# A change to a kernel

A Trainium2 kernel in Tile. Each change is traced through the code before it is run; then its result is given, and at the end why.

## The inputs

From the reference program:

~~~python
D_MODEL = 1024
BATCH = 1
SEQ = 1024
DEPTH = 1
N_META = 16
CHUNK = 128
PAD = CHUNK - N_META
HEAD_DIM = 64
SB_HEADS = 4
SB_W = SB_HEADS * HEAD_DIM
SSD_HEADS = 8
SSD_W = SSD_HEADS * HEAD_DIM
SSD_GROUPS = 2
SSD_STATE = 128
SSD_CONV = 4
SSD_CONV_DIM = SSD_W + 2 * SSD_GROUPS * SSD_STATE
HG_HEADS = 4
HG_DK = 64
HG_DV = 64
HG_W = HG_HEADS * HG_DV
D_MIX = SB_W + SSD_W + HG_W
D_FF = 4 * D_MODEL
EPS = 1e-6
TINY = 1e-30
IN_SIZES = (SB_W, SB_W, SB_W,
            SSD_W, SSD_W, SSD_GROUPS * SSD_STATE, SSD_GROUPS * SSD_STATE, SSD_HEADS,
            HG_HEADS * HG_DK, HG_HEADS * HG_DK, HG_W, HG_W)
D_IN = 3 * SB_W + 2 * SSD_W + 2 * SSD_GROUPS * SSD_STATE + SSD_HEADS + 2 * HG_HEADS * HG_DK + 2 * HG_W
kernel_name = 'hymba_sb_ssd_hgrn2_block'
_first_inputs = setup_inputs
_narrow_inputs = setup_inputs
~~~

The reference program's inputs, by name, type and shape:

~~~text
x: float32 [1, 1024, 1024]
meta_tokens: float32 [16, 1024]
hg_lb_logits: float32 [1, 256]
norm_mix_w: float32 [1, 1024]
w_in: float32 [1, 1024, 3336]
sb_q_norm: float32 [1, 64]
sb_k_norm: float32 [1, 64]
sb_out_norm: float32 [1, 4, 64]
ssd_conv_w: float32 [1, 4, 1024]
ssd_conv_b: float32 [1, 1024]
ssd_dt_bias: float32 [1, 8]
ssd_A_log: float32 [1, 8]
ssd_D: float32 [1, 8]
ssd_norm_w: float32 [1, 2, 256]
hg_out_norm: float32 [1, 4, 64]
w_out: float32 [1, 1024, 1024]
norm_mlp_w: float32 [1, 1024]
w_up: float32 [1, 1024, 4096]
w_down: float32 [1, 4096, 1024]
~~~

## The kernel

This version passes the check below. Parts that the changes do not touch are left out, as marked.

~~~python
from contextlib import ExitStack
import concourse.bass as bass
import concourse.tile as tile
from concourse import mybir
from concourse.masks import make_identity
from concourse._compat import with_exitstack
F32 = mybir.dt.float32
F32R = mybir.dt.float32r
BF16 = mybir.dt.bfloat16
U8 = mybir.dt.uint8
AF = mybir.ActivationFunctionType
ALU = mybir.AluOpType
P = 128
D = 1024
KC = D // P
SEQ = 1024
NT = SEQ // P
NM = 16
L = SEQ + NM
G3 = L + 16
# ... lines 21 to 26 stand in the diff
C_QK = 0
C_V = 512
C_Z = 768
C_X = 1280
C_DT = 2304
C_Q = 2312
C_F = 2568
C_I = 2824
NV = 264
PIECES = ((0, NM + 2 * P), (NM + 2 * P, 3 * P), (NM + 5 * P, 3 * P))
LEVELS = (1, 2, 4, 8, 16, 32, 64)
MIXK = (0, 1, 6, 7, 2, 3, 4, 5)
TILES = [(0, NM)] + [(NM + i * P, P) for i in range(NT)]
ITR = (7, 0)
PRE = (24, 16, 24, 14, 22, 28)
# ... lines 42 to 48 stand in the diff
def outer(ap, shape):
    return ap.rearrange("p (o n) -> p o n", o=1).broadcast_to(shape)
@with_exitstack
def tile_hybrid_block(
    ctx: ExitStack,
    tc: tile.TileContext,
    x, meta, norm_mix_w, w_in, sb_q_norm, sb_k_norm, sb_out_norm,
    conv_w, conv_b, dt_bias, a_log, ssd_d, ssd_norm_w, hg_out_norm,
# ... lines 57 to 68 stand in the diff
        return i
    def queue(i):
        if fixed[0] and last[0] is not None:
            behind(i, last[0])
        last[0] = i
        return i
    def mm(*a, **k):
        return queue(nc.tensor.matmul(*a, **k))
    def tr(*a, **k):
# ... lines 78 to 83 stand in the diff
        cnt[0] += 1
        return pool.tile([P] + list(shape), dt, tag=tag, bufs=BUFS[tag], name=f"{tag}_{cnt[0]}")
    def const(shape, name, dt=F32):
        return pool.tile([P] + list(shape), dt, tag=name, bufs=1, name=name)
    def ps(tag):
        cnt[0] += 1
        return psp.tile([P, 512], F32, tag=tag, bufs=PBUFS[tag], name=f"{tag}_{cnt[0]}")
    def dram(shape, name):
        return drp.tile(list(shape), F32, name=name)
    w_in, w_out, w_up, w_down = w_in[0], w_out[0], w_up[0], w_down[0]
    xf, outf = x[0], out[0]
    dr_x = dram([8, P, L], "dr_x")
    dr_qf = dram([2, P, L], "dr_qf")
    dr_f = dram([2, P, L], "dr_f")
    dr_k = dram([2, P, L], "dr_k")
    dr_z = dram([SEQ, 512], "dr_z")
# ... lines 100 to 105 stand in the diff
        if lastcp[0] is not None:
            behind(i, lastcp[0])
    def rms_r(ss, m, n):
        G.tensor_scalar(ss[:m, :n], ss[:m, :n], 1.0, EPS, ALU.mult, ALU.add)
        rms_last[0] = G.tensor_tensor(ss[:m, :n], ss[:m, :n], mhalf[:m, :n], op=ALU.pow)
    rms_last = [None]
    def rms_tile(tag="rr"):
        return sb([8], tag)
    def gemm_steps(dst, lhs, rhs, ks=range(KC)):
        ops = [(k, a, b) for k in ks for a, b in ((0, 0), (0, 1), (1, 0))]
        for j, (k, a, b) in enumerate(ops):
            mm(dst, lhsT=lhs(k, a), rhs=rhs(k, b), start=(j == 0), stop=(j == len(ops) - 1))
            yield
    def run(steps):
        for _ in steps:
            pass
    def take(steps, n):
        for _ in range(n):
            if next(steps, True):
                break
    def gemm(*args, **kw):
        for _ in gemm_steps(*args, **kw):
            pass
    xts, wvs = {}, []
    def load_x(i):
        xt = sb([G3], "g3")[:, 0:D]
        SY.dma_start(xt[:TILES[i][1]], meta if i == 0 else xf[(i - 1) * P:i * P, :])
        xts[i] = xt
    def stage_wv(q):
        st = sb([512], "st" if q < 3 else "a4").rearrange("p (k n) -> p k n", n=256)
        SY.dma_start(st, w_in[q * 256:(q + 1) * 256, C_V:C_V + 256].rearrange("(k p) n -> p k n", p=P))
        wvs.extend([st[:, 0, :], st[:, 1, :]])
    rows = sb([512], "a3")
# ... lines 139 to 144 left out
    wdt = sb([72], "sm")[:, 0:64].rearrange("p (k n) -> p k n", n=8)
# ... lines 146 to 157 left out
    ident = const([P], "ident")
# ... lines 159 to 161 left out
    nwt = const([3, KC], "nwt")
    pt = ps("pa")
    tr(pt[:, 0:8], rows[0:8, 0:P], ident[0:8, 0:8])
    V.tensor_copy(nwt[:, 0, :], pt[:, 0:8])
# ... lines 166 to 168 left out
    rowsel = sb([512], "igt")[:, 0:P]
    mi = const([2, P], "mi", F32R)
    identr, smask = mi[:, 0], mi[:, 1]
    wqk = const([64], "wqk")
    dbc = const([4, 8], "dbc")[:, 0:3]
    cwb = const([8, 5], "cwb")
    def more_constants():
# ... lines 176 to 182 stand in the diff
            SY.dma_start(dbc[:, j, :], src.broadcast_to([P, 8]))
        pt = ps("pa")
        tr(pt[:, 0:24], rows[0:24, 0:P], ident[0:24, 0:24])
        V.tensor_copy(nwt[:, 1:3, :], pt[:, 8:24].rearrange("p (a k) -> p a k", k=KC))
        pt = ps("pa")
        for f in range(8):
            tr(pt[:, 5 * f:5 * f + 5], crow[0:5, f * P:(f + 1) * P], ident[0:5, 0:5])
        V.tensor_copy(cwb, pt[:, 0:40].rearrange("p (a k) -> p a k", k=5))
        V.tensor_copy(identr, ident)
        V.tensor_copy(ident4.rearrange("p (h t) -> p h t", t=P), outer(ident, [P, 4, P]))
# ... lines 193 to 195 left out
        V.scalar_tensor_tensor(wqk, wqk, 0.125, wk_[:, 0:64], ALU.mult, ALU.mult)
    def masks():
        G.memset(rowsel, 0.0)
        G.affine_select(rowsel, rowsel, pattern=[[0, P]], base=-127, channel_multiplier=1,
                        compare_op=ALU.not_equal, fill=1.0)
        tmp = sb([512], "a1")
# ... lines 202 to 205 left out
        hm = sb([7, 64], "a2")
# ... lines 207 to 215 left out
    hT = [[sb([4, L], "g1", F32R) for _ in range(2)] for _ in range(2)]
    def hx(k, a, c0, n):
        return hT[k // 4][a][:, k % 4, c0:c0 + n]
    def load_cols(c0, w):
        w.extend(sb([KC, 512], "g2", F32R) for _ in range(2))
        for k in range(KC):
            st = sb([512], "st")
# ... lines 223 to 225 left out
    xns = {}
    def in_norm(i):
        m = TILES[i][1]
        xt = xts[i]
        xn = sb([K4], "k4")[:, 0:D]
        r = rms_tile()
        after(A.activation(xn[:m], xt[:m], AF.Square, scale=D ** -0.5, accum_out=r[:m, 0:1]))
        rms_r(r, m, 1)
        V.tensor_scalar(xn[:m], xt[:m], r[:m, 0:1], None, ALU.mult)
        xns[i] = xn
    def in_tr(i, q):
        col, m = TILES[i]
        pt = ps("pa")
        for j in range(4):
            k = 4 * q + j
            tr(pt[:, j * P:j * P + m], xns[i][:m, k * P:(k + 1) * P], ident[:m, :m])
        src = pt.rearrange("p (k t) -> p k t", t=P)[:, :, 0:m]
        hi, lo = hT[q][0][:, :, col:col + m], hT[q][1][:, :, col:col + m]
        urgent[0] = A.copy(hi, src)
        V.tensor_tensor(lo, src, hi, op=ALU.subtract)
# ... lines 246 to 252 stand in the diff
        G.memset(t, 0.0)
    wv = [sb([KC, NV], t, F32R) for t in ("wsA", "wsB")]
    vt = [None, None]
    order = [1, 2, 0, 3, 4, 5, 6, 7, 8]
    wq = []
    def in_gemm(n, i):
        m = TILES[i][1]
        pv = ps(("mq", "pc")[n % 2])
        yield from tok_steps(pv[:m, :NV], i, wv, 0, NV)
        if i:
            j = (i - 1) // 4
            if vt[j] is None:
                vt[j] = sb([G3], "g3")[:, 0:D].rearrange("p (a b) -> p a b", b=256)
            A.copy(vt[j][:, (i - 1) % 4, :], pv[:m, 0:256])
# ... lines 267 to 272 left out
    fixed[0] = True
# ... lines 274 to 305 left out
    def decays():
        V.tensor_tensor(dtt, dtt, b9(dbc[:, 0, :]), op=ALU.add)
        e = sb([9, 8], "sm")
        V.scalar_tensor_tensor(e, dtt, -1.0, dtt, ALU.mult, ALU.max)
        A.activation(e, e, AF.Exp, scale=-1.0)
        u1 = sb([9, 8], "sm")
        V.tensor_scalar(u1, e, 1.0, None, ALU.add)
        lg = sb([9, 8], "sm")
        A.activation(lg, u1, AF.Ln)
        er = sb([9, 8], "sm")
        V.scalar_tensor_tensor(er, u1, -1.0, e, ALU.add, ALU.subtract)
        V.reciprocal(u1, u1)
        V.tensor_tensor(er, er, u1, op=ALU.mult)
        V.tensor_tensor(lg, lg, er, op=ALU.subtract)
        V.scalar_tensor_tensor(dtt, dtt, 0.0, lg, ALU.max, ALU.add)
        an = sb([8], "rr")
        A.activation(an, dbc[:, 1, :], AF.Exp)
        gt = sb([9, 8], "sm")
        V.scalar_tensor_tensor(gt, dtt, -1.0, b9(an), ALU.mult, ALU.mult)
        A.activation(gt, gt, AF.Exp)
        gz = sb([G3], "g3")
        gs = sb([G3], "g3")
        G.memset(gs[0:8], 0.0)
        V.memset(gz[0:8, L:L + 1], 0.0)
        for g0 in range(0, 9, 3):
            yield
            pt = ps("pa")
# ... lines 333 to 338 left out
            else:
                col = TILES[g0][0]
# ... lines 341 to 345 left out
        cw = sb([K4], "k4")
# ... lines 347 to 354 left out
        pt = ps("pa")
        for i, (col, m) in enumerate(TILES):
# ... lines 357 to 361 left out
        pt = ps("pa")
# ... lines 363 to 366 left out
    def load_blk(c0):
        w = sb([KC * NV], "wsA" if nblk[0] % 2 == 0 else "wsB", F32R)
# ... lines 369 to 371 left out
        for q in range(2):
            st = sb([512], "st").rearrange("p (k n) -> p k n", n=P)
# ... lines 374 to 381 left out
    def conv_piece(f, w, j):
        c0, n = PIECES[j]
        pu = ps("mf")[:, :n]
        yield from feat_steps(pu, w, c0, n)
        u = sb([CU], "cu")
# ... lines 387 to 393 left out
        a = sb([3 * P], "ca")[:, 0:n]
# ... lines 395 to 402 left out
    def fq_piece(p, wf, wq_, j):
        c0, n = PIECES[j]
        pf = ps("mf")[:, :n]
        yield from feat_steps(pf, wf, c0, n)
        fg = sb([3 * P], "ca")[:, 0:n]
        kg = sb([CU], "cu")[:, 0:n]
        A.activation(fg, pf, AF.Sigmoid)
        A.activation(kg, pf, AF.Sigmoid, scale=-1.0)
# ... lines 411 to 413 left out
        pq = ps("mf")[:, :n]
        yield from feat_steps(pq, wq_, c0, n)
        q = sb([CU], "cu")[:, 0:n]
        A.activation(q, pq, AF.Sigmoid)
        V.tensor_tensor(q, pq, q, op=ALU.mult)
        G.tensor_mul(fg, fg, q)
# ... lines 420 to 424 left out
        lateral.append((nfill[0], p, kg, i0, o0, ni))
    def fq_dots():
        _, p, kg, i0, o0, ni = lateral.pop(0)
        pd = ps("pa")
        for i in range(ni):
# ... lines 430 to 436 stand in the diff
        V.reduce_sum(r[:m, :nh], nf[:m, :nh], axis=mybir.AxisListType.X)
        rms_r(r, m, nh)
        V.tensor_tensor(nf[:m, :nh], sv, inner(r[:m, :nh], [m, nh, 64]), op=ALU.mult)
        return nf
    def stack(src, m, tag, bank):
        hl = sb([4, 2, 64], tag, F32R)
        A.copy(hl[:m, :, 0, :], src)
        V.tensor_tensor(hl[:m, :, 1, :], src, hl[:m, :, 0, :], op=ALU.subtract)
        pt = ps(bank)
        hf = hl.bitcast(F32)
        for h in range(4):
            tr(pt[:, h * P:h * P + m], hf[:m, h].rearrange("p a d -> p (a d)"), ident[:m, :m])
        return pt
    kT = [sb([G3], "g3", F32R) for _ in range(4)]
# ... lines 451 to 454 left out
        pq = ps("mq" if i else "pc")
# ... lines 456 to 462 left out
    def prep_b(i):
        col, m = TILES[i]
        nf = nfs[i]
        pt = stack(nf[:m, 4:8] if i else nf[:m, 0:4], m, "a3", "pc")
# ... lines 467 to 470 left out
        pt = stack(nf[:, 0:4], m, "a2", "mq")
        qh = sb([512], "a4" if i % 2 else "qb", F32R)
        ql = sb([512], "a5" if i % 2 else "f4", F32R)
# ... lines 474 to 479 left out
    def scores(i, h):
# ... lines 481 to 486 left out
        kp = sb([G3 if tag == "g3" else K4], tag)
        sg = sb([G3 if tag == "g3" else K4], tag)
        for j in range(npc):
            c0, c1 = cuts[j], cuts[j + 1]
            pz = ps("pa")
            last = j == npc - 1
# ... lines 493 to 505 left out
    def values(i, h, po, ahead):
        sg = sgs.pop((i, h))
        for g0 in range(0, i, 4):
            grp = range(g0, min(i, g0 + 4))
            pw = ps("pb")
            for j in grp:
                tr(pw[:, (j - g0) * P:(j - g0 + 1) * P], sg[:, NM + j * P:NM + (j + 1) * P], ident)
            wT = sb([512], "wT")
# ... lines 514 to 522 left out
        for _ in ahead:
            fill(HGAP)
        if h == 3:
            pw = ps("pb")
            tr(pw[:, 0:P], wm[i % 2].rearrange("p h s -> p (h s)"), ident)
            wT = sb([512], "wT")
            urgent[0] = A.copy(wT[:, 0:P], pw[:, 0:P])
            fill(VGAP)
            mm(po[:, 0:256], lhsT=wT[:, 0:P], rhs=vmb, start=False, stop=True)
    def z_tile(i):
        pz = ps("mf")
        yield from tok_steps(pz, i, wz, 0, 512)
        zs = sb([512], "igt")
        A.activation(zs, pz, AF.Sigmoid)
        V.tensor_tensor(zs, pz, zs, op=ALU.mult)
        SY.dma_start(dr_z[(i - 1) * P:i * P, :], zs)
    im, wz = [None], []
    def ig_steps(i, w):
# ... lines 541 to 547 stand in the diff
        yield from gemm_steps(pz, lambda k, a: hx(k, a, col, P), lambda k, a: w[a][k])
        zs = sb([512], "st")
        A.copy(zs[:, 0:256], pz[:, 0:256])
        A.activation(zs[:, 256:512], pz[:, 256:512], AF.Sigmoid)
        V.tensor_tensor(zs[:, 256:512], pz[:, 256:512], zs[:, 256:512], op=ALU.mult)
        SY.dma_start(dr_ig[(i - 1) * P:i * P, :], zs)
# ... lines 554 to 556 left out
    def under(steps, loads, first=0, gap=8):
        for n, _ in enumerate(steps):
            if n >= first and (n - first) % gap == 0:
                next(loads, None)
            yield
# ... lines 562 to 583 left out
    def load_wi():
        for k in range(KC):
# ... lines 586 to 588 left out
                wk = [sb([G3], "g3", F32R)[:, 0:D].rearrange("p (k n) -> p k n", n=512) for _ in range(2)]
            for a in range(2):
                wi[a].append(wk[a][:, k % 2, :])
            st = sb([512], "st")
# ... lines 593 to 616 left out
    fixed[0] = True
# ... lines 618 to 653 left out
            po = ps("pc")
# ... lines 655 to 661 left out
    KORDER = (4, 5, 6, 7, 0, 1, 2, 3)
    def load_wo(q):
        if q == 0:
            w = [sb([KC, 512], "g2", F32R) for _ in range(2)]
        else:
            w = [sb([4 * L], "g1", F32R)[:, 0:4096].rearrange("p (k n) -> p k n", n=512) for _ in range(2)]
        wo.append(w)
        sts = []
        if q == 1:
            for k in KORDER[::2]:
                st = sb([G3], "g3")[:, 0:D].rearrange("p (k n) -> p k n", n=512)
# ... lines 673 to 677 left out
                sts.append(sb([512], "st"))
# ... lines 679 to 682 left out
    sst = const([512], "sst")
    hst = const([2, 2, 64], "mi")
    def ssd_x(xb, m):
        pt = ps("pb")
        for j in range(4):
            tr(pt[:m, j * P:(j + 1) * P], xb[:, j, :m], ident)
        xt = sb([8, 64], "a1")
        A.copy(xt[:m].rearrange("p h d -> p (h d)"), pt[:m])
        return xt
    def ssd_b(xb, m):
        pb = ps("mq")
        for j in range(2):
            tr(pb[:m, j * P:(j + 1) * P], xb[:, 4 + j, :m], ident)
        bt = sb([CU], "cu")
# ... lines 697 to 699 left out
        xd = sb([8, 64], "a2")
        G.tensor_tensor(xd[:m], xt[:m], inner(dtt[:m, c, :], [m, 8, 64]), op=ALU.mult)
        xw = sb([8, 64], "a3")
# ... lines 703 to 705 left out
        pst = ps("mq")
# ... lines 707 to 710 left out
    def hg_levels(qb, kx, f4, S, levels, m):
        for b in levels:
# ... lines 713 to 717 left out
            if qb is not None:
                qv = qb.rearrange("p q (n t b) -> p q n t b", t=2, b=b)
                sv = S.rearrange("p q (n t b) -> p q n t b", t=2, b=b)
                pl = ps("pa")
                for p in range(2):
                    mm(pl[:, p * P:(p + 1) * P], lhsT=kx[:, p, :], rhs=qv[:, 2 * p:2 * p + 2, :, 1, :],
                       start=True, stop=True)
                lq = V.tensor_tensor(qv[:, :, :, 1, :], qv[:, :, :, 1, :],
                                     fv[:, :, :, 0, 0:1].broadcast_to([P, 4, n, b]), op=ALU.mult)
# ... lines 727 to 729 left out
                behind(lastcp[0], lq)
            lastkv[0] = G.tensor_tensor(kv[:, :, :, 0, :], kv[:, :, :, 0, :],
                                        f2[:, :, :, 1, 0:1].broadcast_to([P, 2, n, b]), op=ALU.mult)
            if 2 * b < m or qb is not None:
                G.tensor_tensor(fv[:, :, :, 0, 0], fv[:, :, :, 0, 0], fv[:, :, :, 1, 0], op=ALU.mult)
    def hg_tokens(kx, m):
# ... lines 736 to 742 stand in the diff
        pk = ps("pc")
        for p in range(2):
            mm(pk[:, p * P:(p + 1) * P], lhsT=kt[:m, p * P:(p + 1) * P], rhs=iv[:m, p * P:(p + 1) * P],
               start=True, stop=True)
        return pk.rearrange("p (q h d) -> p q h d", q=4, d=64)
    def halves(fn):
        for h in range(2):
            fn(slice(64 * h, 64 * h + 64), h)
    def meta_states(steps):
        xb = sb([K4], "k4")[:, 0:8 * NM].rearrange("p (f t) -> p f t", t=NM)
        SY.dma_start(xb, dr_x[:, :, 0:NM].rearrange("f p t -> p f t"))
        kx = sb([CU], "cu")[:, 0:256].rearrange("p (q t) -> p q t", t=P)
        SY.dma_start(kx[:, :, 0:NM], dr_k[:, :, 0:NM].rearrange("f p t -> p f t"))
        f4 = sb([4, P], "f4")
        for h in range(2):
            SY.dma_start(f4[:, h::2, 0:NM], dr_f[:, :, 0:NM].rearrange("f p t -> p f t"))
        hg_levels(None, kx, f4, None, (1, 2, 4, 8), NM)
        xt, bt = ssd_x(xb, NM), ssd_b(xb, NM)
        _, xw = ssd_scaled(xt, 0, NM)
        take(steps, 12)
        kt = hg_tokens(kx, NM)
        take(steps, 12)
        pst = ssd_state(bt, xw, NM)
        A.copy(sst, pst)
        take(steps, 8)
        pk = hg_kv(kt, im[0], NM)
# ... lines 769 to 775 stand in the diff
        xn = [sb([K4 if t == "k4" else w], t)[:, 0:w] for t in tags]
        r, r2 = rms_tile(), rms_tile()
        for j, t in enumerate(xn):
            after(A.activation(t, hh[:, j * w:(j + 1) * w], AF.Square, scale=D ** -0.5, accum_out=r[:, j:j + 1]))
        if len(xn) > 1:
            G.tensor_tensor(r[:, 0:1], r[:, 0:1], r[:, 1:2], op=ALU.add)
# ... lines 782 to 798 stand in the diff
        t0 = (c - 1) * P
        cs = slice(NM + t0, NM + t0 + P)
        mix = sb([KC * NV], "wsA" if c % 2 else "wsB", F32R)
        mix = mix[:, 0:2 * KC * P].rearrange("p (a k n) -> p a k n", a=2, n=P)
        mixes[c] = mix
        if c <= 2:
            if c == 1:
                hgt[1] = sb([4, P], "qb"), sb([4, P], "f4"), sb([4, P], "a5")
            else:
                qf = sb([G3], "g3")[:, 0:D].rearrange("p (a q t) -> p a q t", a=2, t=P)
                hgt[0] = qf[:, 0], qf[:, 1], sb([4, P], "wT")
            halves(lambda s, h: G.memset(hgt[c % 2][0][s, 1 - h::2, :], 0.0))
            G.memset(hgt[c % 2][2], 0.0)
        qb, f4, S = hgt[c % 2]
        halves(lambda s, h: SY.dma_start(qb[s, h::2, :], dr_qf[:, s, cs].rearrange("f p t -> p f t")))
        kx = sb([CU], "cu")[:, 0:256].rearrange("p (q t) -> p q t", t=P)
        SY.dma_start(kx, dr_k[:, :, cs].rearrange("f p t -> p f t"))
        for h in range(2):
            SY.dma_start(f4[:, h::2, :], dr_f[:, :, cs].rearrange("f p t -> p f t"))
        xb = sb([K4], "k4")[:, 0:D].rearrange("p (f t) -> p f t", t=P)
        SY.dma_start(xb, dr_x[:, :, cs].rearrange("f p t -> p f t"))
        dec = sb([K4], "k4")[:, 0:D].rearrange("p (h t) -> p h t", t=P)
        SY.dma_start(dec, dr_g[:, cs].rearrange("(o h) t -> o h t", o=1).broadcast_to([P, 8, P]))
        ig = sb([512], "igt")
# ... lines 823 to 829 stand in the diff
        y = sb([8, 64], "wT")
        yf = y.rearrange("p h d -> p (h d)")
        ot = sb([3 * P], "ca")[:, 0:256].rearrange("p (h d) -> p h d", d=64)
        for n, b in enumerate(LEVELS):
            hg_levels(qb, kx, f4, S, (b,), P)
            if n <= 1:
                dg = dec[:, 4 * n:4 * n + 4, :].rearrange("p h t -> p (h t)")
                behind(V.tensor_tensor_scan(dg, dg, ident4, 0.0, ALU.mult, ALU.add), lastcp[0])
            if n == 0:
                xt = ssd_x(xb, P)
            elif n == 1:
                bt = ssd_b(xb, P)
            elif n == 2:
                pc = ps("pb")
                for g in range(2):
                    mm(pc[:, g * P:(g + 1) * P], lhsT=xb[:, 4 + g, :], rhs=xb[:, 6 + g, :], start=True, stop=True)
                py = ps("mq")
# ... lines 847 to 852 left out
            elif n in (3, 4):
# ... lines 854 to 856 left out
                if n == 3:
                    behind(G.tensor_tensor(xt, xt, inner(dbc[:, 2, :], [P, 8, 64]), op=ALU.mult), lastkv[0])
                    if nc_:
                        xn = mlp_pre(nc_, ("k4",))
                else:
                    behind(G.tensor_tensor(y, y, xt, op=ALU.add), lastkv[0])
            if n == 5:
                behind(G.tensor_tensor(xw, xd, inner(cwt[:, c, 1, :], [P, 8, 64]), op=ALU.mult), lastkv[0])
            elif n == 6:
                behind(G.tensor_tensor(ot, ig[:, 0:256].rearrange("p (h d) -> p h d", d=64),
                                       inner(dtok[:, c - 1].rearrange("p a b -> p (a b)"), [P, 4, 64]),
                                       op=ALU.mult), lastkv[0])
            if n >= 5 and nc_:
                take(steps, 2)
                mlp_tr(nc_, xn, (n - 5,))
                take(steps, per - 2)
# ... lines 873 to 879 stand in the diff
        take(steps, 1)
        V.tensor_tensor(yf, py, yf, op=ALU.add)
        V.tensor_tensor(yf, yf, zt, op=ALU.mult)
        rs = rms_tile()
        for g in range(2):
            A.activation(xd[:, 4 * g:4 * g + 4, :], y[:, 4 * g:4 * g + 4, :], AF.Square, scale=256 ** -0.5,
                         accum_out=rs[:, g:g + 1])
        kt = hg_tokens(kx, P)
        po = ps("pc")
        G.tensor_scalar(qb[64:P, 0::2, :], qb[64:P, 1::2, :], 1.0, 0.0, ALU.mult, ALU.add)
        for q in range(4):
            if q % 2 == 0:
                mm(po[:, q * 64:(q + 2) * 64], lhsT=qb[:, q, :], rhs=hst[:, q // 2], start=True, stop=False)
            mm(po[:, q * 64:(q + 1) * 64], lhsT=S[:, q, :], rhs=ig[:, q * 64:(q + 1) * 64], start=False, stop=q % 2 == 1)
# ... lines 894 to 897 left out
        ro = rms_tile("ro")
        sq = sb([3 * P], "ca")[:, 0:256]
        A.activation(sq, otf, AF.Square, scale=64 ** -0.5)
# ... lines 901 to 909 left out
        s3 = sst.rearrange("p (h d) -> p h d", d=64)
        V.tensor_tensor(s3, s3, inner(tot[:, c - 1, :], [P, 8, 64]), op=ALU.mult)
        V.tensor_tensor(sst, pst, sst, op=ALU.add)
# ... lines 913 to 916 left out
        p2 = ps("pc")
        for j in range(2):
            tr(p2[:, j * P:(j + 1) * P], ob[:, j * P:(j + 1) * P], ident)
        pt = ps("mq")
# ... lines 921 to 928 left out
        urgent[0] = A.copy(mix[:, 0, 0:4, :], p4)
        V.tensor_tensor(mix[:, 1, 0:4, :], p4, mix[:, 0, 0:4, :], op=ALU.subtract)
        take(steps, 1000)
    def out_steps(c):
        t0 = (c - 1) * P
        mix = mixes[c]
        hh = sb([G3], "g3")[:, 0:D]
        SY.dma_start(hh, xf[t0:t0 + P, :])
        h2.append(hh)
        for q in range(2):
            pp = ps("mf")
            yield from gemm_steps(pp, lambda k, a: mix[:, a, k, :], lambda k, a: wo[q][a][:, k, :],
                                  ks=KORDER)
            V.tensor_tensor(hh[:, q * 512:(q + 1) * 512], pp, hh[:, q * 512:(q + 1) * 512], op=ALU.add)
# ... lines 943 to 991 stand in the diff
    first = ig_all(range(0, 4))
    take(first, 30)
    meta_states(first)
    run(first)
# ... lines 996 to 1052 stand in the diff
def kernel(**inputs):
    import numpy as _np
    import concourse.bacc as _bacc
    from concourse.bass_utils import run_bass_kernel_spmd as _run
    nc = _bacc.Bacc("TRN2", target_bir_lowering=False, num_devices=1)
    arrays, args = {}, []
    for name in _INS:
        a = _np.ascontiguousarray(inputs[name])
        arrays[f"in_{name}_dram"] = a
        args.append(nc.dram_tensor(f"in_{name}_dram", a.shape, mybir.dt.from_np(a.dtype), kind="ExternalInput").ap())
    args.append(nc.dram_tensor("out_0_dram", (1, SEQ, D), F32, kind="ExternalOutput").ap())
    with tile.TileContext(nc, schedule_with_timeline_sim=True) as tc:
        tile_hybrid_block(tc, *args)
    r = _run(nc, [arrays], core_ids=[0])
    return r.results[0]["out_0_dram"]
~~~

## The check

Each version is built for the chip and then run in the instruction-level simulator with its race detector on. The run must end, and the outputs must be finite and agree with the reference within bounds. A version can fail by a data race, a semaphore race, a deadlock, NaN or inf, wrong values, a read of memory that it has not written, or a refusal by the build. The simulator fills memory that was never written with NaN and refuses most reads of bytes that still belong to an earlier tile. Tile gives a tile its slot at its first write; tiles of one tag take their slots in the order in which the code first writes them, while other ready work may be reordered; a deadlock over slots is found when the kernel is built.

## Change 1, to the kernel above

~~~diff
--- before.py
+++ after.py
@@ -21,6 +21,7 @@
 K4 = L + 48
 CU = 3 * P + 4
 NF = 32
+NQ = NF // 2
 EPS = 1e-6
 TINY = 1e-30
 NEG = -1e30
@@ -42,7 +43,7 @@
 FILL = (0, 20, 24, 28, 16, 40, 40, 46, 46)
 SGAP, HGAP, VGAP, LOADGAP, BGAP, QGAP, WGAP = 1, 6, 9, 20, 8, 3, 12
 BUFS = dict(g1=4, g2=2, g3=8, wsA=1, wsB=1, k4=4, st=3, a1=1, a2=1, a3=1, a4=1, a5=1, qb=1, f4=1, wT=2,
-            igt=1, kt=1, ob=1, cu=3, ca=2, rr=6, ro=2, sm=4)
+            igt=1, cu=3, ca=2, rr=6, ro=2, sm=4, sst=1)
 PBUFS = dict(mf=2, mq=1, pa=2, pb=1, pc=2)
 def inner(ap, shape):
     return ap.rearrange("p (n o) -> p n o", o=1).broadcast_to(shape)
@@ -57,12 +58,26 @@
     w_out, norm_mlp_w, w_up, w_down, out,
 ):
     nc = tc.nc
-    V, A, G, SY = nc.vector, nc.scalar, nc.gpsimd, nc.sync
+    pinned = [False]
     fixed, last, lastkv, lastcp, urgent = [False], [None], [None], [None], [None]
     def behind(i, j):
         tc.add_manual_dep(i.ins, j.ins.name,
                           mybir.DependencyInfo(mybir.DependencyClass.NoSync, mybir.DependencyReason.DATA),
                           reason="issue order")
+    class Pinned:
+        def __init__(self, eng):
+            self.eng, self.last = eng, None
+        def __getattr__(self, name):
+            fn = getattr(self.eng, name)
+            def issue(*a, **k):
+                i = fn(*a, **k)
+                if pinned[0]:
+                    if self.last is not None:
+                        behind(i, self.last)
+                    self.last = i
+                return i
+            return issue
+    V, A, G, SY = (Pinned(e) for e in (nc.vector, nc.scalar, nc.gpsimd, nc.sync))
     def after(i):
         if urgent[0] is not None:
             behind(i, urgent[0])
@@ -78,6 +93,7 @@
         return queue(nc.tensor.transpose(*a, **k))
     pool = ctx.enter_context(tc.tile_pool(name="sb", bufs=1))
     psp = ctx.enter_context(tc.tile_pool(name="psp", bufs=1, space=bass.MemoryType.PSUM))
+    kto = pool.tile([P, 512], F32, tag="kto", bufs=1, name="kto")
     drp = ctx.enter_context(tc.tile_pool(name="drp", bufs=1, space=bass.MemoryType.DRAM))
     cnt = [0]
     def sb(shape, tag, dt=F32):
@@ -100,6 +116,9 @@
     dr_ig = dram([SEQ, 512], "dr_ig")
     dr_o = dram([SEQ, 256], "dr_o")
     dr_g = dram([8, L], "dr_g")
+    dr_h = dram([SEQ, D], "dr_h")
+    dr_u = dram([NF, P, SEQ], "dr_u")
+    dr_m = dram([NQ, P, 512], "dr_m")
     def split_scaled(src, hi, lo, sc):
         after(A.activation(hi, src, AF.Identity, scale=sc))
         i = V.scalar_tensor_tensor(lo, src, sc, hi, ALU.mult, ALU.subtract)
@@ -176,7 +195,7 @@
         crow = sb([K4], "k4")
         SY.dma_start(crow[0:4, 0:D], conv_w[0])
         SY.dma_start(crow[4:5, 0:D], conv_b)
-        wk_ = sb([256], "ob")
+        wk_ = kto[:, 256:512]
         SY.dma_start(wqk, sb_q_norm.broadcast_to([P, 64]))
         SY.dma_start(wk_[:, 0:64], sb_k_norm.broadcast_to([P, 64]))
         for j, src in enumerate((dt_bias, a_log, ssd_d)):
@@ -246,7 +265,7 @@
     def tok_steps(dst, i, w, n0, n1):
         col, m = TILES[i]
         return gemm_steps(dst, lambda k, a: hx(k, a, col, m), lambda k, a: w[a][:, k, n0:n1])
-    vmb = sb([256], "kt")
+    vmb = kto[:, 0:256]
     V.memset(vmb, 0.0)
     wm = [const([4, 32], f"wm{j}") for j in range(2)]
     for t in wm:
@@ -430,7 +449,7 @@
             mm(pd[:, 2 * i:2 * i + 2], lhsT=kg[:, o0 + i * P:o0 + (i + 1) * P], rhs=blk1, start=True, stop=True)
         V.tensor_copy(dtok[:, i0:i0 + ni, p, :], pd[:, 0:2 * ni].rearrange("p (a b) -> p a b", b=2))
     def head_norm(src, m, nh, tag="a1"):
-        nf = sb([8 if tag == "a1" else 4, 64], tag)
+        nf = sb([8, 64], tag) if tag == "a1" else kto[:, 256:512].rearrange("p (h d) -> p h d", d=64)
         sv = src[:m, :nh * 64].rearrange("p (h d) -> p h d", d=64)
         r = rms_tile("rr" if tag == "a1" else "ro")
         A.activation(nf[:m, :nh], sv, AF.Square, scale=64 ** -0.5)
@@ -541,7 +560,7 @@
         pz = ps("mf")
         if i == 0:
             gemm(pz[:NM, :256], lambda k, a: hx(k, a, 0, NM), lambda k, a: w[a][k][:, 0:256])
-            im[0] = sb([256], "ob")
+            im[0] = kto[:, 256:512]
             A.copy(im[0][:NM], pz[:NM, :256])
             return
         col = TILES[i][0]
@@ -736,7 +755,7 @@
         pt = ps("pc")
         for p in range(2):
             tr(pt[:m, p * P:(p + 1) * P], kx[:, p, :m], ident)
-        kt = sb([256], "kt")
+        kt = kto[:, 0:256]
         A.copy(kt[:m], pt[:m, 0:256])
         return kt
     def hg_kv(kt, iv, m):
@@ -769,7 +788,7 @@
         G.memset(hst, 0.0)
         halves(lambda s, h: V.tensor_copy(hst[s, :, h, :], pk[s, 0:2, h, :]))
     h2, mixes, hgt = [], {}, {}
-    hn, ups = [None, None], []
+    hn = []
     def mlp_pre(c, tags):
         hh = h2[c - 1]
         w = D // len(tags)
@@ -782,17 +801,20 @@
         rms_r(r, P, 1)
         for j, t in enumerate(xn):
             A.activation(t, hh[:, j * w:(j + 1) * w], AF.Identity, scale=r[:, 0:1])
+        SY.dma_start(dr_h[(c - 1) * P:c * P, :], hh)
         return xn
+    def mlp_banks(xn, q, tag):
+        pt = ps(tag)
+        w = D // len(xn)
+        for j in range(4):
+            col = (4 * q + j) * P
+            tr(pt[:, j * P:(j + 1) * P], xn[col // w][:, col % w:col % w + P], ident)
+        return pt.rearrange("p (k t) -> p k t", t=P)
     def mlp_tr(c, xn, qq=(0, 1), tag="mf"):
-        half, off = (c - 1) // 4, ((c - 1) % 4) * P
-        w = D // len(xn)
+        off = (c - 1) * P
         for q in qq:
-            pt = ps(tag)
-            for j in range(4):
-                col = (4 * q + j) * P
-                tr(pt[:, j * P:(j + 1) * P], xn[col // w][:, col % w:col % w + P], ident)
-            src = pt.rearrange("p (k t) -> p k t", t=P)
-            hi, lo = (hn[half][a][:, 4 * q:4 * q + 4, off:off + P] for a in range(2))
+            src = mlp_banks(xn, q, tag)
+            hi, lo = (hn[a][:, 4 * q:4 * q + 4, off:off + P] for a in range(2))
             urgent[0] = A.copy(hi, src)
             V.tensor_tensor(lo, src, hi, op=ALU.subtract)
     def chunk(c, steps, per):
@@ -823,7 +845,7 @@
         SY.dma_start(ig, dr_ig[t0:t0 + P, :])
         zt = sb([512], "a4")
         SY.dma_start(zt, dr_z[t0:t0 + P, :])
-        ob = sb([256], "ob")
+        ob = kto[:, 256:512]
         SY.dma_start(ob, dr_o[t0:t0 + P, :])
         nc_ = c - 2 if 3 <= c <= 6 else None
         xd, xw = sb([8, 64], "a2"), sb([8, 64], "a3")
@@ -873,7 +895,7 @@
             else:
                 take(steps, per)
         if c == 8:
-            ups.append(first_up())
+            first_up()
         py = ps("pb")
         for h in range(8):
             mm(py[:, h * 64:(h + 1) * 64], lhsT=dec[:, h, :], rhs=xd[:, h, :], start=True, stop=True)
@@ -943,49 +965,247 @@
     def ig_all(tiles):
         for i in tiles:
             yield from ig_steps(i, wi)
-    def load_up(c):
-        if c == 0:
-            t = [sb([K4], "k4", F32R)[:, 0:D].rearrange("p (k n) -> p k n", n=256) for _ in range(4)]
-            w = [[t[2 * (k // 4) + a][:, k % 4, :] for k in range(KC)] for a in range(2)]
+    S = {}
+    def split(hi, lo, src, lo_on=V):
+        A.copy(hi, src)
+        lo_on.tensor_tensor(lo, src, hi, op=ALU.subtract)
+    def pair_sums(j, xn):
+        cs = slice(j * P, (j + 1) * P)
+        b21 = mlp_banks(xn, 0, "pa")
+        t0 = sb([G3], "g3")[:, 0:D].rearrange("p (a k t) -> p a k t", a=2, t=P)
+        t1 = sb([G3], "g3")[:, 0:D].rearrange("p (a k t) -> p a k t", a=2, t=P)
+        c21, s1, c11, c12 = t0[:, 0], t0[:, 1], t1[:, 0], t1[:, 1]
+        A.copy(c21, b21)
+        G.tensor_tensor(c11, hn[0][:, 0:4, cs], hn[1][:, 0:4, cs], op=ALU.add)
+        yield
+        b22 = mlp_banks(xn, 1, "pc")
+        V.tensor_tensor(s1, b22, c21, op=ALU.add)
+        G.tensor_tensor(c21, c11, c21, op=ALU.subtract)
+        yield
+        def both(i, src, lo_on=V):
+            hi, lo = (S[i][a][:, :, cs] for a in range(2))
+            split(hi, lo, src, lo_on)
+        both("22", b22)
+        G.tensor_tensor(c12, hn[0][:, 4:8, cs], hn[1][:, 4:8, cs], op=ALU.add)
+        yield
+        both("s1", s1)
+        G.tensor_tensor(c11, s1, c11, op=ALU.subtract)
+        yield
+        both("s3", c21)
+        G.tensor_tensor(c12, c12, c11, op=ALU.subtract)
+        yield
+        both("s2", c11)
+        yield
+        both("s4", c12, G)
+        yield
+    def product(pp, w, x, start=False):
+        ops = [(k, a, b) for k in range(4) for a, b in ((0, 0), (0, 1), (1, 0))]
+        for n, (k, a, b) in enumerate(ops):
+            mm(pp, lhsT=w[:, a, k, :], rhs=x[b][:, k, :], start=start and n == 0, stop=n == 11,
+               skip_group_check=not start)
+            yield
+    lraw, lw, banks = {}, {}, {}
+    def left_load(q):
+        if q < NQ:
+            lraw[q] = sb([G3], "g3")[:, 0:D].rearrange("p (k n) -> p k n", n=P)
+            SY.dma_start(lraw[q], w_up[:, 2 * q * P:(2 * q + 1) * P].rearrange("(k p) n -> p k n", p=P))
+    def left_split(q, h):
+        t = sb([K4], "k4", F32R)[:, 0:D].rearrange("p (a k n) -> p a k n", a=2, n=P)
+        for k in range(4):
+            split_scaled(lraw[q][:, 4 * h + k, :], t[:, 0, k, :], t[:, 1, k, :], nwt[:, 1, 4 * h + k:4 * h + k + 1])
+        lw[q, h] = t
+    def left_prep(q, h):
+        if h == 0:
+            left_load(q + 1)
+        left_split(q, h)
+    def left_mm(q, h):
+        if h == 0:
+            banks[q] = ps(("mf", "pb", "mf", "mq")[q % 4])
+        yield from product(banks[q], lw[q, h], [hn[a][:, 4 * h:4 * h + 4] for a in range(2)], start=h == 0)
+    def left_post(q, h):
+        if h == 0:
+            t = sb([512], ("a1", "a3")[q % 2])
+            A.copy(t, banks[q])
+            SY.dma_start(dr_m[q], t)
         else:
-            t = sb([4 * L], "g1", F32R)[:, 0:4096].rearrange("p (a k n) -> p a k n", a=2, n=256)
-            w = [[t[:, a, k, :] for k in range(KC)] for a in range(2)]
-        for q in range(4):
-            st = sb([512], "st").rearrange("p (k n) -> p k n", n=256)
-            SY.dma_start(st, w_up[q * 256:(q + 1) * 256, c * 256:(c + 1) * 256].rearrange("(k p) n -> p k n", p=P))
-            for j in range(2):
-                k = 2 * q + j
-                split_scaled(st[:, j, :], w[0][k], w[1][k], nwt[:, 1, k:k + 1])
-        return w
-    def load_down(c):
-        w = sb([4 * L], "g1", F32R)[:, 0:4096].rearrange("p (f a n) -> p f a n", f=2, n=D)
-        for j in range(2):
-            for q in range(2):
-                st = sb([512], "st")
-                qs_ = slice(q * 512, (q + 1) * 512)
-                SY.dma_start(st, w_down[(2 * c + j) * P:(2 * c + j + 1) * P, qs_])
-                G.tensor_scalar(w[:, j, 0, qs_], st, 1.0, 0.0, ALU.mult, ALU.add)
-                V.tensor_tensor(w[:, j, 1, qs_], st, w[:, j, 0, qs_], op=ALU.subtract)
-        return w
-    us = {}
-    def up_steps(c, w, j, halves_=(0, 1)):
-        if (c, j) not in us:
-            if c % 2 == 0:
-                u = sb([KC * NV], "wsA" if j == 0 else "wsB", F32R)[:, 0:2048]
-                u = u.rearrange("p (h a n) -> p h a n", h=2, a=2)
-                us[c, j] = [u[:, 0], u[:, 1]]
+            t = sb([512], ("a4", "sst")[q % 2])
+            A.activation(t, banks[q], AF.Relu)
+            G.tensor_mul(t, t, t)
+            SY.dma_start(dr_u[2 * q, :, 0:512], t)
+    raw, m1s, t1s, t2s, ra, Rb, Sb, rw, mid = {}, {}, {}, {}, {}, {}, {}, {}, {}
+    ncs, NCS = [0], 3 * NQ
+    def quad_load(q):
+        raw[q] = []
+        for h in range(2):
+            t = sb([G3], "g3")[:, 0:D].rearrange("p (k n) -> p k n", n=256)
+            SY.dma_start(t, w_up[h * 512:(h + 1) * 512, q * 256:(q + 1) * 256].rearrange("(k p) n -> p k n", p=P))
+            raw[q].append(t)
+    def quad_scale(q, h):
+        for k in range(4):
+            A.mul(raw[q][h][:, k, :], raw[q][h][:, k, :], nwt[:, 1, 4 * h + k:4 * h + k + 1])
+    def half(q, h, j):
+        return raw[q][h][:, :, j * P:(j + 1) * P]
+    def sum_tile(n):
+        return sb([512], ("wT", "wT", "a5")[n % 3]).rearrange("p (k n) -> p k n", n=P)
+    def sum_1(q):
+        t1s[q] = sum_tile(2 * q)
+        G.tensor_tensor(t1s[q], half(q, 0, 1), half(q, 0, 0), op=ALU.subtract)
+    def sum_2(q):
+        t2s[q] = sum_tile(2 * q + 1)
+        G.tensor_tensor(t2s[q], half(q, 1, 1), t1s[q], op=ALU.subtract)
+        G.tensor_tensor(half(q, 0, 1), half(q, 1, 1), half(q, 0, 1), op=ALU.subtract)
+    def sum_4(q):
+        G.tensor_tensor(half(q, 1, 0), half(q, 1, 0), t2s[q], op=ALU.subtract)
+    def m1_load(q):
+        m1s[q] = sb([512], ("a1", "a3")[q % 2])
+        SY.dma_start(m1s[q], dr_m[q])
+    def c_tile():
+        ncs[0] += 1
+        n = NCS - ncs[0]
+        return sb([512], ("a4", "st")[n % 2] if n < 6 else ("a4", "st", "igt")[n % 3])
+    def keep_u(f, half_, src):
+        V.scalar_tensor_tensor(src, src, 0.0, src, ALU.max, ALU.mult)
+        SY.dma_start(dr_u[f, :, half_ * 512:(half_ + 1) * 512], src)
+    def right_prep(o, q):
+        src = {"R6": lambda: t2s[q], "S5": lambda: t1s[q], "R7": lambda: half(q, 0, 1), "S3": lambda: half(q, 1, 1),
+               "R4": lambda: half(q, 1, 0)}[o]()
+        t = sb([K4], "k4", F32R)[:, 0:D].rearrange("p (a k n) -> p a k n", a=2, n=P)
+        split(t[:, 0], t[:, 1], src)
+        rw[o, q] = t
+        if o == "R6":
+            sum_4(q)
+    def right_mm(o, q):
+        if o == "R6":
+            Rb[q] = ps("pa")
+        elif o == "S5":
+            Sb[q] = ps("pc")
+        yield from product(Sb[q] if o[0] == "S" else Rb[q], rw[o, q],
+                           S[{"R6": "s2", "S5": "s1", "R7": "s3", "S3": "s4", "R4": "22"}[o]], start=o in ("R6", "S5"))
+    def right_post(o, q):
+        if o == "R6":
+            ra[q] = sb([512], "st")
+            V.tensor_tensor(ra[q], Rb[q], m1s[q], op=ALU.add)
+        elif o == "R7":
+            c = c_tile()
+            V.tensor_tensor(c, Rb[q], m1s[q], op=ALU.add)
+            V.tensor_tensor(c, Sb[q], c, op=ALU.add)
+            keep_u(2 * q + 1, 1, c)
+        elif o == "S3":
+            c = c_tile()
+            V.tensor_tensor(c, Sb[q], ra[q], op=ALU.add)
+            keep_u(2 * q + 1, 0, c)
+        elif o == "R4":
+            c = c_tile()
+            V.tensor_tensor(c, Rb[q], m1s[q], op=ALU.add)
+            keep_u(2 * q, 1, c)
+    STEPS = [[(1, [0]), (2, [0, 1])], [(3, [0, 1, 2])]]
+    STEPS += [[(s % 4, list(range(s, s + 4)))] for s in range(13)]
+    STEPS += [[(1, [13, 14, 15])], [(2, [14, 15]), (3, [15])]]
+    acc, Tu, Su, Tr, Sr, slabs = {}, {}, {}, {}, {}, []
+    def acc_load(t):
+        acc[t] = sb([G3], "g3")[:, 0:D]
+        SY.dma_start(acc[t], dr_h[t * P:(t + 1) * P, :])
+    def t_unit(o, k):
+        n = 7 * (k % 4) + o
+        if n not in Tu:
+            i, j = divmod(n, 4)
+            if i >= len(slabs):
+                if i == 5:
+                    slabs.append([sb([KC * NV], t, F32R)[:, 0:2048].rearrange("p (u b n) -> p u b n", b=2, n=512)
+                                  for t in ("wsA", "wsB")])
+                else:
+                    tag = ("g1", "g1", "g2", "g1", "g2", None, "g1")[i]
+                    slabs.append(sb([4 * L] if tag == "g1" else [4096], tag, F32R)[:, 0:4096].rearrange(
+                        "p (u b n) -> p u b n", b=2, n=512))
+            s = slabs[i]
+            Tu[n] = s[j // 2][:, j % 2] if isinstance(s, list) else s[:, j]
+        return Tu[n]
+    def s_unit(o):
+        if o not in Su:
+            if o < 4:
+                t = sb([K4], "k4", F32R)[:, 0:D].rearrange("p (a k n) -> p a k n", a=2, n=P)
+                Su[o] = [t[:, 0], t[:, 1]]
             else:
-                us[c, j] = [sb([K4], "k4", F32R)[:, 0:1024].rearrange("p (a n) -> p a n", a=2) for _ in range(2)]
-        for half in halves_:
-            u = us[c, j][half]
-            pu = ps("mf")
-            yield from gemm_steps(pu, lambda k, a: w[a][k][:, j * P:(j + 1) * P], lambda k, a: hn[half][a][:, k, :])
-            sq = sb([512], "a2" if half == 0 else "a4")
-            ru = sb([512], "a1" if half == 0 else "a3")
-            A.activation(ru, pu, AF.Relu)
-            V.tensor_mul(sq, ru, ru)
-            A.copy(u[:, 0, :], sq)
-            V.tensor_tensor(u[:, 1, :], sq, u[:, 0, :], op=ALU.subtract)
+                Su[o] = [sb([512], t, F32R).rearrange("p (k n) -> p k n", n=P)
+                         for t in (("st", "st"), ("a1", "a3"), ("a4", "st"))[o - 4]]
+        return Su[o]
+    def t_load(b, k):
+        if k >= NQ:
+            return
+        if b not in Tr:
+            Tr[b] = kto if b == "12" else sb([512], {"11": "sst", "22": "qb", "21": "f4"}[b])
+        i, j = int(b[0]) - 1, int(b[1]) - 1
+        SY.dma_start(Tr[b], w_down[(2 * k + i) * P:(2 * k + i + 1) * P, j * 512:(j + 1) * 512])
+    def s_load(b, s):
+        if s >= len(STEPS):
+            return
+        if b not in Sr:
+            Sr[b] = sb([512], {"11": "wT", "12": "wT", "21": "a5", "22": "igt"}[b]).rearrange("p (k n) -> p k n", n=P)
+        i, j = int(b[0]) - 1, int(b[1]) - 1
+        n = 0
+        for t, ks in STEPS[s]:
+            src = dr_u[2 * ks[0] + j:2 * ks[-1] + j + 1:2, :, (t + 4 * i) * P:(t + 4 * i + 1) * P]
+            SY.dma_start(Sr[b][:, n:n + len(ks), :], src.rearrange("f p t -> p f t"))
+            n += len(ks)
+    TB = ("11", "11", "11", "22", "12", "21", "22")
+    SB_ = ("11", "21", "11", "21", "11", "12", "22")
+    def t_aux(j):
+        k, o = divmod(j, 7)
+        if k >= NQ:
+            return
+        u = t_unit(o, k)
+        split(u[:, 0], u[:, 1], Tr[TB[o]], G if k < 2 or o >= 4 else V)
+        x, y, z, w = (Tr[b] for b in ("11", "12", "22", "21"))
+        if o == 0:
+            G.tensor_tensor(x, y, x, op=ALU.subtract)
+        elif o == 1:
+            G.tensor_tensor(x, z, x, op=ALU.subtract)
+        elif o == 3:
+            G.tensor_tensor(y, z, y, op=ALU.subtract)
+            G.tensor_tensor(z, w, x, op=ALU.subtract)
+            t_load("11", k + 1)
+        elif o >= 4:
+            t_load(TB[o], k + 1)
+    def s_aux(s, o):
+        if s >= len(STEPS):
+            return
+        n = sum(len(ks) for _, ks in STEPS[s])
+        a, b, c, d = (Sr[i][:, 0:n] for i in ("11", "12", "21", "22"))
+        if o == 0:
+            G.tensor_tensor(c, c, d, op=ALU.add)
+        u = s_unit(o)
+        split(u[0][:, 0:n], u[1][:, 0:n], Sr[SB_[o]][:, 0:n])
+        if o == 0:
+            G.tensor_tensor(a, c, a, op=ALU.subtract)
+        elif o == 1:
+            G.tensor_tensor(c, b, a, op=ALU.subtract)
+        elif o == 2:
+            G.tensor_tensor(a, d, a, op=ALU.subtract)
+        else:
+            s_load(SB_[o], s + 1)
+    down_banks = {}
+    CHAIN = (("pa", 0, 0), ("pc", 1, 1), ("pa", 0, 1), ("pc", 0, 1), ("pa", 1, 1), ("mf", 0, 0), ("pa", 1, 0))
+    def down_mm(s, o):
+        n = 0
+        for t, ks in STEPS[s]:
+            tag = CHAIN[o][0]
+            start = o in (0, 1, 5)
+            if start:
+                down_banks[s, t, tag] = ps(tag)
+            pd = down_banks[s, t, tag]
+            ops = [(i, a, b) for i in range(len(ks)) for a, b in ((0, 0), (0, 1), (1, 0))]
+            for m, (i, a, b) in enumerate(ops):
+                mm(pd, lhsT=Su[o][a][:, n + i, :], rhs=t_unit(o, ks[i])[:, b, :], start=start and m == 0,
+                   stop=m == len(ops) - 1, skip_group_check=not start)
+                yield
+            n += len(ks)
+    def down_post(s, o):
+        tag, i, j = CHAIN[o]
+        for t, ks in STEPS[s]:
+            r, cs = t + 4 * i, slice(j * 512, (j + 1) * 512)
+            V.tensor_tensor(acc[r][:, cs], down_banks[s, t, tag], acc[r][:, cs], op=ALU.add)
+            if ks[-1] == NQ - 1 and o >= 3:
+                SY.dma_start(outf[r * P:(r + 1) * P, cs], acc[r][:, cs])
     fill(1000)
     for g in side:
         run(g)
@@ -996,57 +1216,104 @@
     wo0 = load_wo(0)
     chunk(1, under(ig_all(range(4, 9)), wo0, 0, WGAP), 15)
     run(wo0)
-    hn[0] = [sb([4 * L], "g1", F32R)[:, 0:4096].rearrange("p (k n) -> p k n", n=512) for _ in range(2)]
+    hn.extend(sb([4 * L], "g1", F32R)[:, 0:4096].rearrange("p (k n) -> p k n", n=512) for _ in range(2))
     wo1 = load_wo(1)
     for c in range(2, 8):
         chunk(c, under(out_steps(c - 1), wo1, 0, 5), 5)
     def first_up():
-        w = load_up(0)
         xns[5] = mlp_pre(5, ("qb", "f4"))
         xns[6] = mlp_pre(6, ("a5", "igt"))
-        return w
+        left_load(0)
+        left_load(1)
+        left_split(0, 0)
+        left_split(0, 1)
     def tail_steps():
         yield from out_steps(7)
-        yield from up_steps(0, ups[0], 0, (0,))
+        yield from left_mm(0, 0)
+        left_post(0, 0)
+        yield from left_mm(0, 1)
+        left_post(0, 1)
     chunk(8, tail_steps(), 5)
-    hn[1] = [sb([KC, 512], "g2", F32R) for _ in range(2)]
+    pinned[0] = True
+    xns[7] = mlp_pre(7, ("wT", "wT"))
+    ps0 = pair_sums(0, xns[5])
     t8 = out_steps(8)
-    take(t8, 30)
-    for c in (5, 6):
-        for q in range(2):
-            mlp_tr(c, xns[c], (q,), "pa")
-            take(t8, 4)
-    xns[7] = mlp_pre(7, ("wT", "wT"))
+    left_load(2)
+    take(t8, 24)
+    left_split(1, 0)
+    next(ps0)
     run(t8)
-    xns[8] = mlp_pre(8, ("qb", "f4"))
-    u1 = up_steps(0, ups[0], 1, (0,))
-    take(u1, 14)
-    mlp_tr(7, xns[7], (0,), "pa")
-    take(u1, 4)
-    mlp_tr(7, xns[7], (1,), "pa")
-    run(u1)
-    mlp_tr(8, xns[8], tag="pa")
-    fixed[0] = False
-    def down(c, wd, t):
-        half, off = t // 4, (t % 4) * P
-        for q in range(2):
-            qs_ = slice(q * 512, (q + 1) * 512)
-            pd = ps("pa" if q == 0 else "pc")
-            gemm(pd, lambda k, a: us[c, k][half][:, a, off:off + P], lambda k, a: wd[:, k, a, qs_], ks=range(2))
-            V.tensor_tensor(h2[t][:, qs_], pd, h2[t][:, qs_], op=ALU.add)
-            if c == NF // 2 - 1 and (q == 1 or t == NT - 1):
-                s0 = q * 512 if t == NT - 1 else 0
-                SY.dma_start(outf[t * P:(t + 1) * P, s0:(q + 1) * 512], h2[t][:, s0:(q + 1) * 512])
-    wu, wd = ups[0], load_down(0)
-    for c in range(NF // 2):
-        if c:
-            wu, wd = load_up(c), load_down(c)
+    next(ps0)
+    slab = lambda tag: sb([4 * L] if tag == "g1" else [4096], tag, F32R)[:, 0:4096].rearrange(
+        "p (a k n) -> p a k n", a=2, n=512)
+    for i, tag in (("s2", "g2"), ("s3", "g2"), ("22", "g1"), ("s1", "g1")):
+        t = slab(tag)
+        S[i] = [t[:, 0], t[:, 1]]
+    S["s4"] = [sb([KC * NV], t, F32R)[:, 0:2048].rearrange("p (k n) -> p k n", n=512) for t in ("wsA", "wsB")]
+    def background():
+        yield
+        xns[8] = mlp_pre(8, ("qb", "f4"))
+        yield
+        yield from ps0
+        for j in range(1, 4):
+            yield from pair_sums(j, xns[5 + j])
+    order_ = [("L", 0, 1)]
+    for q in range(2, NQ):
+        order_ += [("L", 0, q), ("L", 1, q - 1)]
+    order_ += [("L", 1, NQ - 1), ("R6", 0)]
+    for q in range(NQ - 2):
+        order_ += [("S5", q), ("R7", q), ("R6", q + 1), ("S3", q), ("R4", q)]
+    e, z = NQ - 2, NQ - 1
+    order_ += [("R6", z), ("S5", e), ("S5", z), ("R7", e), ("R7", z), ("S3", e), ("S3", z), ("R4", e), ("R4", z)]
+    D0 = len(order_)
+    order_ += [("D", s, o) for s in range(len(STEPS)) for o in range(7)]
+    at = {}
+    def when(i, fn, *args):
+        at.setdefault(max(0, i), []).append((fn, args))
+    for q in range(NQ):
+        i6 = order_.index(("R6", q))
+        when(i6 - 8, quad_load, q)
+        when(i6 - 5, quad_scale, q, 0)
+        when(i6 - 4, quad_scale, q, 1)
+        when(i6 - 4, sum_1, q)
+        when(i6 - 3, sum_2, q)
+        when(i6 - 2, m1_load, q)
+    for b in ("11", "12", "22", "21"):
+        when(D0 - 16, t_load, b, 0)
+    for b in ("21", "22", "11", "12"):
+        when(D0 - 8, s_load, b, 0)
+    for i, t in ((-10, 1), (-9, 5), (-8, 2), (-7, 6), (0, 3), (1, 7), (3, 0), (4, 4)):
+        when(D0 + i, acc_load, t)
+    for j in range(7 * NQ):
+        when(D0 + j - 12, t_aux, j)
+    for s in range(len(STEPS)):
+        for o in range(7):
+            when(D0 + (o - 2 if s == 0 else 7 * s + o - 5), s_aux, s, o)
+    def prep(i):
+        if i < D0:
+            it = order_[i]
+            if it[0] == "L":
+                if i:
+                    left_prep(it[2], it[1])
+            else:
+                right_prep(*it)
+    bg = background()
+    prep(1)
+    for i, it in enumerate(order_):
+        if i + 2 < len(order_):
+            prep(i + 2)
+        for fn, args in at.get(i, ()):
+            fn(*args)
+        if it[0] == "L":
+            run(left_mm(it[2], it[1]))
+            left_post(it[2], it[1])
+            next(bg, None)
+        elif it[0] == "D":
+            run(down_mm(it[1], it[2]))
+            down_post(it[1], it[2])
         else:
-            down(0, wd, 0)
-        for j in range(2):
-            run(up_steps(c, wu, j, (0, 1) if c else (1,)))
-        for t in range(0 if c else 1, NT):
-            down(c, wd, t)
+            run(right_mm(*it))
+            right_post(*it)
 _INS = ["x", "meta_tokens", "norm_mix_w", "w_in", "sb_q_norm", "sb_k_norm", "sb_out_norm",
         "ssd_conv_w", "ssd_conv_b", "ssd_dt_bias", "ssd_A_log", "ssd_D", "ssd_norm_w", "hg_out_norm",
         "w_out", "norm_mlp_w", "w_up", "w_down"]
~~~

### Trace

1. Hunks in order.
 - `NQ` = 16 is added. Tags `kt` and `ob` leave `BUFS`; `sst=1` enters it.
 - `Pinned` wraps V, A, G and SY. With `pinned[0]` true, each instruction gets a NoSync edge behind the previous one on its engine.
 - `kto` [128,512] fp32 replaces `kt` (columns 0:256) and `ob` (256:512) for `wk_`, `vmb`, `head_norm`, `im`, `kt` and `ob`.
 - DRAM tiles `dr_h`, `dr_u`, `dr_m` are new. `mlp_pre` also stores `hh` to `dr_h`; `mlp_banks` is split out; `hn` is two g1 tiles.
 - The MLP becomes a seven-product scheme: left products, right products R6/S5/R7/S3/R4, then a down phase over `STEPS`.
 - The driver changes: `pinned[0] = True` after `chunk(8, ...)`, then `order_`, `when` and `prep`.

2. `kto`. Space: kt 1024 B plus ob 1024 B become 2048 B, so there is no growth. Could one user overwrite another? `wk_` is consumed in `more_constants`. `vmb` is last read in `values`, before `hg_tokens` writes columns 0:256. `im[0]` is written in the first `ig_steps` and read by `hg_kv(kt, im[0], NM)`, from the other half. The old tags had one buffer each, and in code order their lifetimes do not overlap. Tile orders overlapping accesses of the one tile. Closed.

3. Algebra of the right side, with X as left and W as right matrix. `t1s` = B12−B11; `t2s` = B22−T1; `half(q,0,1)` becomes B22−B12; `sum_4` leaves B21−T2 = −T4 in `half(q,1,0)`. In `pair_sums`: s1 = A21+A22, s3 = A11−A21, s2 = S1−A11, s4 = A12−S2. R6 gives P6, plus `m1s` = U2. R7 gives U3, plus Sb (P5) = C22, stored at `keep_u(2q+1, 1)`. S3 gives P5+P3+U2 = C12. R4 gives U3−P4 = C21. All four agree with the product.

4. Accumulation. `Rb` opens with start in R6 and continues in R7 and R4 without it; the V reads between are ordered by Tile. By the Trainium skill's PSUM page a matmul without `first_mm` adds where the written bit is set, so the continued sums hold. Banks: pa holds Rb[q] and Rb[q+1], within two; pc holds Sb. The total is still 2+1+2+1+2 = 8 banks.

5. New operands. G ops read SBUF only (`c11`, `c12`, `half`, `Tr`, `Sr`). V ops take at most one PSUM tensor (`Rb[q]` with `m1s[q]`). Rows fit: 2·4·512 = 4096 in g1/g2, 2048 in wsA of 2112. No fault here.

6. Liveness once pinned. All five queues now follow code order (`fixed[0]` holds PE too), so a first write whose slot is freed only by later instructions needs care. Indices of `order_`: L items 0 to 29; R6 0 at 30; block q has S5 at 31+5q, R7 32+5q, R6(q+1) 33+5q, S3 34+5q, R4 35+5q. The last block, q=13, puts R6 14 at 98, S3 13 at 99, R4 13 at 100. Then R6 15 at 101, S5 14 at 102, S5 15 at 103, and so on to 109; D0 = 110.

7. Left phase. k4: `lw` for (1,0), (2,0), (1,1) gives three live of four. g3, at its start: three `lraw`, two pair sums and one `hh`, six of eight. `background` needs about 29 calls against 30 L items, so S is full before index 30. wT of `xns[7]` is last read by pair 2, items 14 to 20; `sum_1(0)` comes at 26. Free in time.

8. `m1s`, tags a1 and a3, one buffer each. `m1_load(15)` runs at 99, while `m1s[13]` (a3) is read by R4 13 at 100. Does this lock? The DMA waits, but R4 13's `c_tile` is number 42, n=6, tag a4, whose earlier store was issued at 95. V therefore reaches 100 without any later SY instruction. The wait clears.

9. Sum tiles: `("wT", "wT", "a5")[n % 3]`, with wT=2 and a5=1. Middle trip, q=5: R6 5 at 53, `sum_1` at 49, `sum_2` at 50. `t2s` is last read by R6's prep at 51. S5 5 is at 56, so `t1s` is last read by its prep at 54. `sum_1(6)` is at 54 too, and `prep(i + 2)` comes before the `at` functions, so one q is live at a time. Two tiles suffice.

10. Last trips. R6 14 and R6 15 are only three apart (98 and 101), and S5 14 comes after R6 15. Are there still enough slots?
 - `t1s[14]`: n=28, 28%3=1, wT. Its last read is `right_prep("S5", 14)`, called at i=100 (item 102 less 2).
 - `t2s[14]`: n=29, a5; finished at 96.
 - `t1s[15]`: n=30, 30%3=0, wT, written at 97, last read by the prep of item 103 at i=101.
 - `t2s[15]`: n=31, 31%3=1, wT, first written by `sum_2(15)` at 98.
 So at 98 three wT tiles are needed and there are two slots.

11. Can other work free one, as in step 8? `sum_2(15)` on G needs `t1s[14]` or `t1s[15]` released. `t1s[14]` is read by `split` in the prep of S5 14: `A.copy(hi, src)` and V's subtraction, at i=100. On A, the instruction queue holds first the prep of R6 15 at i=99, whose `A.copy(hi, src)` has `src` = `t2s[q]`, that is `t2s[15]`. That copy waits for G's write of `t2s[15]`. `if self.last is not None: behind(i, self.last)` keeps the S5 14 copy behind it, and releasing `t1s[15]` lies later still. The cycle is: G `sum_2(15)` → release of `t1s[14]` → A copy for S5 14 → A copy for R6 15 → G `sum_2(15)`. Nothing unpins; `pinned[0] = True` is never reset.

12. Remaining places. T units: k+4 is written at D0+16+7k+o, and the last read of k is at D0+14+7k+o, so reuse is in time. `STEPS` covers 16 values of k for each t. `Sr` first writes at 102 come after the sum tiles' last reads (at most 101). Su k4 tiles reach four at D0+1. No further fault.

13. Weighing. The numbers, rules and spaces hold in what is printed. The slot cycle of step 11 does not depend on timing: it follows from the pinned order of A, the tag order and the two wT buffers. Slots are assigned while the kernel is built, so the forecast is that the build finds a deadlock over tag wT at the last two quads of the up projection, before any value is computed.

Verdict before the run: it deadlocks (chance of passing: 6 in 100).

### Result

The version deadlocked.

~~~text
DeadlockException: Deadlock detected!
Tile wT_1343_8882 (needed by I-8883, InstTensorTensor from kernel.py::73) is waiting for a slot of tag 'wT' of pool 'sb' (bufs=2); all of that tag's slots are held by wT_1328_8783, wT_1340_8860.
Tile a3_1348_8908 (needed by I-8909, InstDMACopy from kernel.py::73) is waiting for a slot of tag 'a3' of pool 'sb' (bufs=1); all of that tag's slots are held by a3_1318_8715.
If the tiles on a line above must be live at the same time, raise bufs= for their tag or give some of them another tag.
  line 1331, in kernel: with tile.TileContext(nc, schedule_with_timeline_sim=True) as tc:
~~~

## Trying a fix

Steps 10 and 11 found it: wT_1343_8882 is `t2s[15]`; `t1s[14]` and `t1s[15]` hold both wT slots. Tag a3 waits behind that cycle. `t2s` needs a5, always free in time. Separately, `s_aux(1, 0)` at D0+2 precedes loading of "22" at D0+4.

~~~diff
--- before.py
+++ after.py
@@ -1047,5 +1047,5 @@
         return raw[q][h][:, :, j * P:(j + 1) * P]
     def sum_tile(n):
-        return sb([512], ("wT", "wT", "a5")[n % 3]).rearrange("p (k n) -> p k n", n=P)
+        return sb([512], ("wT", "a5")[n % 2]).rearrange("p (k n) -> p k n", n=P)
     def sum_1(q):
         t1s[q] = sum_tile(2 * q)
@@ -1289,5 +1289,5 @@
     for s in range(len(STEPS)):
         for o in range(7):
-            when(D0 + (o - 2 if s == 0 else 7 * s + o - 5), s_aux, s, o)
+            when(D0 + (o - 2 if s == 0 else 7 * s + o - 3), s_aux, s, o)
     def prep(i):
         if i < D0:
~~~

`t1s` now alternates over two wT slots, and a5 holds one `t2s`: index 14 is read at 96, index 15 written at 98. The a3 wait ends at R4 13, item 100. With `o - 3`, `s_aux(1, 0)` follows `s_aux(0, 6)` at D0+4, so A22 is current, and still precedes its matmul at D0+7. Space is unchanged. The risk is an unseen fault in the down phase, whose slots and banks recount within limits. Chance of passing: 83 in 100.

The patched version passed the check.

The build now orders everything and the check passes. That agrees with both causes. The message of the first run reports the slot cause by itself; the stale block is read from the code, since no run tested either hunk alone. The patched version was not run on a chip. The patch cures the faults. It gives up the three-tile rotation, leaving `t2s` one slot, and two trips of lead in every step from 1 on, though only step 1 was short. `wT=3` was another place, if space allows.

## Why change 1 failed

The irregular tail of `order_` sets off the slot fault: R6 14 and R6 15 stand three items apart instead of five, while S5 14 stays behind R6 15. The deciding rule is in the code: `behind(i, self.last)` keeps A in code order, so a slot's last reader must not stand, through pinned orders and data waits, behind the instruction that waits for that slot. It may come later in the code: in the patched version `m1_load(15)` at 99 waits for a read at 100 and gets its slot. Before the change neither the sum tiles nor pinned V, A and G queues existed, so other ready work could be reordered.

The a3 wait is a consequence: the last read of `m1s[13]`, at 100, lies on V behind the R6 15 split, which needs `t2s[15]`.

The second rule concerns data. A tile refilled in place, like `Sr["22"]`, holds whatever was last issued into it in code order; Tile orders the accesses but cannot tell which block was meant. Step 0 runs on the offset `o - 2` and later steps on `o - 5`, so step 1's sum overtook the last of step 0's work and would have added the old block.

On a chip. The build stops while the instructions are being ordered, so no program exists and nothing reaches a chip.

The trace in hindsight. The forecast was right. Steps 10 and 11 decided it.

Step 8 is false for this build: "The wait clears." The message lists the a3 tile as still waiting. V does not reach 100, because the pinned R6 15 split from the prep at 99 stands before it. The step's `c_tile` count is right.

Step 12's "No further fault." is false, and step 13's "hold" falls with it: `s_aux(1, 0)` reads `Sr["22"]` two trips before its refill. In the patched version both stand at D0+4, with `s_aux(0, 6)` registered first. The first run stopped at the slots and settled nothing about values. The passing run bears out the arithmetic of step 3 and, with the two patched lines, the down phase.

To carry over. When engines are pinned to code order and a rotating choice of tags feeds a software pipeline, recount the live tiles per tag at the irregular first and last trips, and, where a new tile finds all of its tag's slots held, check that the last reader of at least one of them does not stand, through pinned orders and data waits, behind the instruction that needs the new tile. Where a tile is refilled in place, check also that the refill comes after the last reader of the old block and before the first reader of the next step.
